# A change to a kernel

A Trainium2 kernel in Tile for eight cores. Each change is traced through the code before it is run; then its result is given, and at the end why.

## The inputs

From the reference program:

~~~python
D_MODEL = 1024
BATCH = 1
SEQ = 1024
DEPTH = 1
ATTN_HEADS = 8
ATTN_KV_HEADS = 2
ATTN_HEAD_DIM = 64
ATTN_GROUP = ATTN_HEADS // ATTN_KV_HEADS
WINDOW = 128
ATTN_BLOCK = WINDOW
ATTN_Q_WIDTH = ATTN_HEADS * ATTN_HEAD_DIM
ATTN_KV_WIDTH = ATTN_KV_HEADS * ATTN_HEAD_DIM
MLSTM_HEADS = 4
MLSTM_QK_DIM = 64
MLSTM_V_DIM = 128
MLSTM_QK_WIDTH = MLSTM_HEADS * MLSTM_QK_DIM
MLSTM_V_WIDTH = MLSTM_HEADS * MLSTM_V_DIM
MLSTM_CHUNK = 128
CONV_WIDTH = 4
D_FF = -(-(8 * D_MODEL) // (3 * 256)) * 256
NORM_EPS = 1e-6
SPLIT_SIZES = (ATTN_Q_WIDTH, ATTN_KV_WIDTH, ATTN_KV_WIDTH,
               2 * MLSTM_QK_WIDTH, MLSTM_V_WIDTH,
               MLSTM_V_WIDTH, MLSTM_HEADS, MLSTM_HEADS,
               D_MODEL, D_MODEL)
IN_WIDTH = sum(SPLIT_SIZES)
kernel_name = "hybrid_swa_sink_alibi_mlstm_gated_swiglu"
_drawn_inputs = setup_float32
def setup_float32(seed: int = 0) -> dict:
    key = jax.random.key(0)
    ks = jax.random.split(key, 20)
    f32 = jnp.float32
    def nrm(k, shape, scale):
        return jax.random.normal(k, shape, f32) * scale
    return {
        "x": nrm(ks[0], (BATCH, SEQ, D_MODEL), 1.0),
        "norm1_g": 1.0 + nrm(ks[1], (DEPTH, D_MODEL), 0.02),
        "w_in": nrm(ks[2], (DEPTH, D_MODEL, IN_WIDTH), D_MODEL ** -0.5),
        "conv_w": nrm(ks[3], (DEPTH, CONV_WIDTH, 2 * MLSTM_QK_WIDTH), CONV_WIDTH ** -0.5),
        "conv_b": nrm(ks[4], (DEPTH, 2 * MLSTM_QK_WIDTH), 0.01),
        "i_bias": nrm(ks[5], (DEPTH, MLSTM_HEADS), 0.1),
        "f_bias": jnp.linspace(3.0, 6.0, MLSTM_HEADS, dtype=f32)[None, :] + nrm(ks[6], (DEPTH, MLSTM_HEADS), 0.1),
        "mlstm_norm_g": 1.0 + nrm(ks[7], (DEPTH, MLSTM_V_WIDTH), 0.02),
        "attn_sinks": nrm(ks[8], (DEPTH, ATTN_HEADS), 0.5),
        "w_attn_branch": nrm(ks[9], (DEPTH, ATTN_Q_WIDTH, D_MODEL), ATTN_Q_WIDTH ** -0.5),
        "w_mlstm_branch": nrm(ks[10], (DEPTH, MLSTM_V_WIDTH, D_MODEL), MLSTM_V_WIDTH ** -0.5),
        "w_out": nrm(ks[11], (DEPTH, D_MODEL, D_MODEL), D_MODEL ** -0.5),
        "norm2_g": 1.0 + nrm(ks[12], (DEPTH, D_MODEL), 0.02),
        "w_ffn_gate": nrm(ks[13], (DEPTH, D_MODEL, D_FF), D_MODEL ** -0.5),
        "w_ffn_up": nrm(ks[14], (DEPTH, D_MODEL, D_FF), D_MODEL ** -0.5),
        "w_ffn_down": nrm(ks[15], (DEPTH, D_FF, D_MODEL), D_FF ** -0.5),
        "final_norm_g": 1.0 + nrm(ks[16], (D_MODEL,), 0.02),
    }
def setup_float32(seed=0):
    import zlib
    import numpy as np
    out = dict(_drawn_inputs(seed))
    spreads = {}
    factors = {'norm1_g': 3.939,
     'conv_b': 30.729,
     'i_bias': 64.0,
     'mlstm_norm_g': 8.0,
     'attn_sinks': 32.361,
     'norm2_g': 4.062,
     'final_norm_g': 8.167}
    for name, (base, spread) in spreads.items():
        noise = np.random.default_rng([zlib.crc32(name.encode()), seed]).standard_normal(out[name].shape)
        drawn = base * np.exp(spread * noise) if base else spread * noise
        out[name] = __import__('jax').numpy.asarray(drawn.astype(out[name].dtype))
    for name, factor in factors.items():
        out[name] = (out[name] * factor).astype(out[name].dtype)
    return out
def setup_inputs():
    return {k: jnp.asarray(v).astype(jnp.bfloat16) for k, v in setup_float32(0).items()}
~~~

## The kernel

This version passes the check below. Parts that the changes do not touch are left out, as marked.

~~~python
import numpy as np
import ml_dtypes
import concourse.bass as bass
from concourse import mybir
from concourse.libnrt import PhysicalAddress, get_dma_mask_from_physical, logical_to_physical_core_id
BF = mybir.dt.bfloat16
F32 = mybir.dt.float32
ACT = mybir.ActivationFunctionType
OP = mybir.AluOpType
POOL = mybir.EngineType.Pool
GROUPS = [list(range(8))]
EPS = 1e-6
P = 128
def input_shard_spec():
    return {
        "w_ffn_gate": (None, None, "hbm"),
        "w_ffn_up": (None, None, "hbm"),
        "w_ffn_down": (None, "hbm", None),
    }
def phys_of_rank(arm, r):
    lg = arm.logical - arm.logical % 8 + r
    return logical_to_physical_core_id(lg, arm.node_id_4 & 1, trn_type="TRN2")
def xfer(arm, r, src, dst, sem, mask):
    pa = PhysicalAddress.from_phys(phys_of_rank(arm, r))
    return bass.RemoteDMATransfer(dma_engine_mask=mask, srcs=[src],
                                  dsts=[bass.Dst(dst, rid=pa.rid, pnc=pa.pnc, write_sem=sem.sem)])
def split_masks(arm, ranks):
    me = arm.pa.phys
    free = 0xffff
    per = 16 // len(ranks)
    order = sorted(ranks, key=lambda r: bin(get_dma_mask_from_physical(me, phys_of_rank(arm, r))).count("1"))
    res = {}
    for r in order:
        m = get_dma_mask_from_physical(me, phys_of_rank(arm, r)) & free
        bits = [e for e in range(16) if m >> e & 1][:per]
        assert len(bits) == per
        res[r] = sum(1 << e for e in bits)
        free &= ~res[r]
    return res
NRING = 9
FREE = 2
def const_arrays():
    i = np.arange(P)
    dist = i[:, None] - np.arange(2 * P)[None, :] + P
    cb = np.zeros((P, 3 * P), np.float32)
    cb[:, 0:P] = np.eye(P)
    cb[:, P:2 * P] = np.where(i[:, None] <= i[None, :], 0.0, -1e30)
    cb[:, 2 * P:] = np.roll(np.eye(P), 64, axis=1)
    ad = np.zeros((8, P, 2 * P), np.float32)
    for c in range(8):
        ok = (dist >= 0) & (dist < P) & ((c > 0) | (np.arange(2 * P)[None, :] >= P))
        ad[c] = np.where(ok, -dist, -1e30)
    tb = np.zeros((8, 64), np.float32)
    for c in range(8):
        for s in range(8):
            j = 7 - s
            tb[c, s] = 1.0 if j < c else 0.0
            tb[c, 8 + s] = 0.0 if j < c else -1e30
        tb[c, 16] = 0.0 if c == 0 else 1.0 / 16
        for h in range(8):
            tb[c, 24 + h] = 2.0 ** -((h + 4 * (c % 2)) % 8 + 1)
# ... lines 62 to 66 left out
    b = ml_dtypes.bfloat16
    return cb.astype(b), ad.astype(b), tb, sel.astype(b)
def kernel(tc, ins, outs):
    nc = tc.nc
    cb_np, ad_np, tb_np, sel_np = const_arrays()
    cb_d, ad_d, tb_d, sel_d = (nc.inline_tensor(a, name=n) for a, n in (
        (cb_np, "cst_b"), (ad_np, "cst_ad"), (tb_np, "cst_tb"), (sel_np, "cst_sel")))
    V, S, G, PE, SP = nc.vector, nc.scalar, nc.gpsimd, nc.tensor, nc.sync
    I32 = mybir.dt.int32
    ET = mybir.EngineType
    with tc.sbuf_pool(name="sb", bufs=1) as sb, tc.sbuf_pool(name="wr", bufs=NRING) as wr, \
            tc.psum_pool(name="ps", bufs=8) as psp, \
            tc.manual_schedule(engines={ET.PE, ET.DVE, ET.Activation, ET.Pool, ET.SP}):
        SHARE = {"dw": "t0", "prT": "t0", "pr": "t1",
                 "xs": "tgt", "wT": "t4", "ob": "t4", "xt": "t5", "ds_": "t5", "pr": "t1", "num": "t6", "fR": "t6", "nl": "t7", "xg": "t7", "zm": "t8", "bs": "gR", "uN": "t12", "xr": "t12", "qT": "t13", "osb": "t13", "scw": "t14", "oT": "t14", "jk": "t15", "dgf2": "t15", "mq": "t16", "hT": "t16", "xo": "xo", "dgf": "t17", "dgr": "t17", "sc": "t10", "hf_": "t10", "cv": "t11", "hh": "t11", "th": "t9"}
        def T(name, shape, dt=BF):
            return sb.tile(shape, dt, name=name, tag=SHARE.get(name, name))
        def PS(name, dt=F32):
            return psp.tile([P, 512 if dt == F32 else 1024], dt, name=name, tag="ps")
        def rsqrt16(name, x, n, fill=()):
            y, b = T(name + "_y", [P, n], F32), T(name + "_b", [P, n], F32)
            fill = list(fill)
            def gap():
                if fill:
                    fill.pop(0)()
            V.tensor_scalar(out=y[:].bitcast(I32), in0=x.bitcast(I32), scalar1=-0.5, scalar2=float(0x5f3759df), op0=OP.mult, op1=OP.add)
            gap()
            for c in (3.0, 12.0):
                if n == 1:
                    V.tensor_scalar(out=b[:], in0=y[:], scalar1=y[:], scalar2=x, op0=OP.mult, op1=OP.mult)
                else:
                    V.tensor_tensor(out=b[:], in0=y[:], in1=y[:], op=OP.mult)
                    gap()
# ... lines 100 to 103 left out
            assert not fill
            return y
        def after(ins_, dep):
            tc.add_manual_dep(ins_.ins, dep.ins.name, mybir.DependencyInfo(mybir.DependencyClass.Sync, mybir.DependencyReason.DATA), reason="pace")
        X = ins["x"][0]
        W = ins["w_in"][0]
        xo, xt = T("xo", [P, 1024]), T("xt", [3, 1024])
        cb, vec, vcw, vg1 = T("cb", [P, 3 * P]), T("vec", [16, P]), T("vcw", [16, P]), T("vg1", [8, P])
        tb, wif = T("tb", [P, 64], F32), T("wif", [P, 8, 8])
        bif, snk, nsnk = T("bif", [P, 8]), T("snk", [P, 8]), T("nsnk", [P, 8], F32)
        sel, ad = T("sel", [4, 4 * P]), T("ad", [P, 256])
        fgb = T("fgb", [P, 1024])
        stream, depth = [], [2]
        def piece(out, in_):
            i = SP.dma_start(out=out, in_=in_)
            if len(stream) >= FREE + 2:
                after(i, stream[-depth[0]])
            stream.append(i)
            return i
        def wcols(src, lo, n, nk=8, dyn=None, tag="w"):
            t = wr.tile([P, 4096 if tag == "w" else 2048], BF, name=tag, tag=tag, bufs=NRING if tag == "w" else 5)
            v = t[:, 0:nk * n].rearrange("p (k c) -> p k c", k=nk)
            cs = src[:, lo:lo + n] if dyn is None else src[:, bass.ds(dyn, n)]
            cs = cs.rearrange("(k p) c -> p k c", p=P)
            m = nk // 2 if nk * n > 2048 else nk
            return v, [piece(v[:, i:i + m], cs[:, i:i + m]) for i in range(0, nk, m)]
        def mqk_piece(k, n):
            return piece(w_mqk[:, k:k + n], W[k * P:(k + n) * P, 768:1280].rearrange("(k p) c -> p k c", p=P))
        def wrows(src, lo, nk, dyn=None):
            t = wr.tile([P, 4096], BF, name="w", tag="w", bufs=NRING)
            v = t[:, 0:nk * 1024].rearrange("p (k c) -> p k c", k=nk)
            rs_ = (src[lo:lo + nk * P, :] if dyn is None else src[bass.ds(dyn, nk * P), :]).rearrange("(k p) c -> p k c", p=P)
            return v, [piece(v[:, i:min(i + 2, nk)], rs_[:, i:min(i + 2, nk)]) for i in range(0, nk, 2)]
        w_mqk = wr.tile([P, 4096], BF, name="w", tag="w", bufs=NRING)[:].rearrange("p (k c) -> p k c", k=8)
        mqk_piece(0, 2)
        SP.dma_start(out=cb[:, 0:P], in_=cb_d.ap()[:, 0:P])
        SP.dma_start(out=vg1[:], in_=ins["norm1_g"].rearrange("a (k p) -> (a k) p", p=P))
        pa_ = nc.scalar.partition_id()
        S.dma_start(out=xo[:], in_=X[bass.ds(pa_ * P, P), :])
        S.dma_start(out=xt[:], in_=X[bass.ds(((pa_ + 7) % 8) * P + 125, 3), :])
        mqk_piece(2, 2)
        SP.dma_start(out=cb[:, P:3 * P], in_=cb_d.ap()[:, P:3 * P])
        mqk_piece(4, 4)
        SP.dma_start(out=wif[:], in_=W[:, 2304:2312].rearrange("(k p) c -> p k c", p=P))
        pid = nc.sync.partition_id()
        half = pid % 2
        SP.dma_start(out=tb[:], in_=tb_d.ap()[bass.ds(pid, 1), :].broadcast_to([P, 64]))
        other = (pid + 1) % 2
        w_mv = wr.tile([P, 4096], BF, name="w", tag="w", bufs=NRING)[:].rearrange("p (k c) -> p k c", k=8)
        depth[0] = 3
        for k, n in ((0, 2), (2, 2), (4, 4)):
            piece(w_mv[:, k:k + n], W[k * P:(k + n) * P, 1280:1792].rearrange("(k p) c -> p k c", p=P))
        for i, hx in enumerate((half, other)):
            SP.dma_start(out=snk[:, 4 * i:4 * i + 4], in_=ins["attn_sinks"][0:1, bass.ds(hx * 4, 4)].broadcast_to([P, 4]))
        SP.dma_start(out=ad[:], in_=ad_d.ap()[bass.ds(pid, 1), :, :].rearrange("a p c -> (a p) c"))
        w_kv, _ = wcols(W, 512, 256, tag="wh")
        depth[0] = 2
        w_q, _ = wcols(W, 0, 256, dyn=half * 256, tag="wh")
        w_mo, _ = wcols(W, 0, 256, dyn=half * 256 + 1792, tag="wh")
        w_ga, _ = wcols(W, 0, 512, dyn=half * 512 + 2312)
        w_gm, _ = wcols(W, 0, 512, dyn=half * 512 + 3336)
        depth[0] = 3
        w_at = []
        for hx in (half, other):
            w_at.append(wr.tile([P, 2048], BF, name="wh", tag="wh", bufs=5)[:].rearrange("p (k c) -> p k c", k=4))
            for i, hy in enumerate((half, other)):
                rows = ins["w_attn_branch"][0][bass.ds(hy * 256, 256), bass.ds(hx * 512, 512)].rearrange("(k p) c -> p k c", p=P)
                if i == 0:
                    piece(w_at[-1][:, 0:2], rows)
                else:
                    stream[-1] = SP.dma_start(out=w_at[-1][:, 2:4], in_=rows)
        w_ml = [wcols(ins["w_mlstm_branch"][0], 0, 512, nk=4, dyn=hx * 512, tag="wh")[0] for hx in (half, other)]
        w_o = [wrows(ins["w_out"][0], 0, 4, dyn=hx * 512)[0] for hx in (half, other)]
        ident, maskT, swp = cb[:, 0:P], cb[:, P:2 * P], cb[:, 2 * P:3 * P]
        trib, onesb, onesf = T("trib", [P, P]), T("onesb", [P, P]), T("onesf", [P, P], F32)
        sct, stS = T("sct", [P, 8], F32), T("stS", [P, 258])
        rsc, ra = T("rsc", [P, 8, 8], F32), T("ra", [P, 8, 258])
        ro = T("ro", [P, 8, 1024])
        va = T("va", [P, 4, 132])
        rQ, kr = T("rQ", [P, 2, P]), T("kr", [P, P])
        rTo = T("rTo", [P, 256])
        rTA, rTM = T("rTA", [P, 4, P]), T("rTM", [P, 4, P])
        rR = T("rR", [P, P], F32)
        rF, rD = T("rF", [P, 8, P]), T("rD", [P, 1024])
        rU, rKV = T("rU", [P, 8, P]), T("rKV", [P, 3 * P])
        wsrc = T("wsrc", [P, 512])
        V.memset(wsrc[:], 0.0)
        V.memset(onesf[:], 1.0)
        V.memset(onesb[:], 1.0)
        V.memset(rsc[:], 0.0)
        V.memset(ra[:], 0.0)
        V.memset(va[:, :, 128:132], 1.0)
        pv_ = nc.vector.partition_id()
        half_v, other_v = pv_ % 2, (pv_ + 1) % 2
        warm = T("warm", [P, 1], F32)
        S.activation(out=warm[:], in_=onesf[:, 0:1], func=ACT.Softplus)
        G.dma_start(out=vcw[:], in_=ins["conv_w"][0].rearrange("a (k p) -> (a k) p", p=P))
        G.dma_start(out=bif[:, 0:4], in_=ins["i_bias"][0:1, :].broadcast_to([P, 4]))
        G.dma_start(out=bif[:, 4:8], in_=ins["f_bias"][0:1, :].broadcast_to([P, 4]))
        G.dma_start(out=vec[0:4, :], in_=ins["conv_b"].rearrange("a (k p) -> (a k) p", p=P))
        G.dma_start(out=vec[12:16, :], in_=ins["mlstm_norm_g"].rearrange("a (k p) -> (a k) p", p=P))
        G.dma_start(out=vec[4:12, :], in_=ins["norm2_g"].rearrange("a (k p) -> (a k) p", p=P))
        with tc.collective(replica_groups=GROUPS, shared_outs=[rU[:], rQ[:], rTo[:], rKV[:], rsc[:], ra[:], ro[:], rTA[:], rTM[:], rF[:], rR[:], rD[:]], sems=21) as cc:
            s_u, s_to, s_q, s_kv, s_sc, s_state, s_ta, s_tm, s_f, s_r, s_d, *sg = cc.sems
            sg, sl = sg[:7], sg[7:]
            loc, sent = [], []
            def settle(lag):
                while len(sent) > lag:
                    slot, n, src = sent.pop(0)
                    if n:
                        cc.wait_inc(slot, n, acquire_for_writing=[src], block_collective=True)
                        continue
                    for arm in tc.SwitchCoreId([POOL], n=256):
                        if arm.logical % 8 < 7:
                            cc.wait_inc(slot, 2 * (7 - arm.logical % 8), acquire_for_writing=[src], block_collective=True)
            def begin(n, src):
                settle(2)
                loc.append(sl[len(loc) % 3])
                sent.append((loc[-1], n, src))
            def pair_send(src, dst, sem):
                begin(16, src)
                for arm in tc.SwitchCoreId([POOL], n=256):
                    cc.remote_dma_fused([xfer(arm, arm.logical % 8 ^ 1, src, dst, sem, 0xffff)], local_sem=loc[-1])
                cc.wait_inc(sem, 16, acquire=[dst])
            def all_send(src, dst, sem):
                begin(14, src)
                for arm in tc.SwitchCoreId([POOL], n=256):
                    rk = arm.logical % 8
                    others = [r for r in range(8) if r != rk]
                    ms = split_masks(arm, others)
                    cc.remote_dma_fused([xfer(arm, r, src, dst[:, 7 - rk], sem, ms[r]) for r in others], local_sem=loc[-1])
                cc.wait_inc(sem, 14, acquire=[dst[:]])
            def later_send(src, dst, sem):
                settle(2)
                slot = sl[len(loc) % 3]
                loc.append(slot)
                sent.append((slot, None, src))
                for arm in tc.SwitchCoreId([POOL], n=256):
                    rk = arm.logical % 8
                    ms = split_masks(arm, [r for r in range(8) if r != rk])
                    if rk < 7:
                        cc.remote_dma_fused([xfer(arm, r, src, dst[:, 7 - rk], sem, ms[r]) for r in range(rk + 1, 8)], local_sem=slot)
                    if rk:
                        cc.wait_inc(sem, 2 * rk, acquire=[dst[:]])
            def next_send(src, dst, sem):
                begin(8, src)
                for arm in tc.SwitchCoreId([POOL], n=256):
                    r = (arm.logical % 8 + 1) % 8
                    m = get_dma_mask_from_physical(arm.pa.phys, phys_of_rank(arm, r))
                    bits = [e for e in range(16) if m >> e & 1][:8]
                    assert len(bits) == 8
                    cc.remote_dma_fused([xfer(arm, r, src, dst, sem, sum(1 << e for e in bits))], local_sem=loc[-1])
                cc.wait_inc(sem, 8, acquire=[dst])
            G.tensor_scalar(out=trib[:], in0=maskT, scalar1=0.0, scalar2=None, op0=OP.is_ge)
            G.dma_start(out=sel[:], in_=sel_d.ap())
# ... lines 259 to 266 left out
            def warm_pe(n):
                for _ in range(n):
                    PE.matmul(pwarm[:], lhsT=wsrc[:, 0:P], rhs=wsrc[:], start=True, stop=True)
# ... lines 270 to 278 left out
            def dw_build(E, t):
                for j in range(4):
                    E.tensor_scalar(out=dw[:, 4 * j + t], in0=ident, scalar1=cwc[:, 4 * j + t:4 * j + t + 1], scalar2=None, op0=OP.mult)
            pu = {}
            def x_t(x_, c):
                pu[c] = [PS("pu", BF) for _ in range(2)]
                for k in range(8):
                    PE.transpose(pu[c][k // 4][:, (k % 4) * P:(k % 4 + 1) * P], x_[:, k * P:(k + 1) * P], ident)
            def u_out(a):
                V.tensor_tensor(out=uT[:, 4 * a:4 * a + 4, P:2 * P], in0=pu[1][a][:, 0:512].rearrange("p (q t) -> p q t", q=4),
                                in1=g1[:, 4 * a:4 * a + 4].unsqueeze(2).to_broadcast([P, 4, P]), op=OP.mult)
            y, b_ = T("y", [P, 4], F32), T("b_", [P, 4], F32)
            MAGIC = float(0x5f3759df)
            def chain(E, c, flag, np_=P):
                x1, y1, b1 = ms[0:np_, c:c + 1], y[0:np_, c:c + 1], b_[0:np_, c:c + 1]
                yield E.tensor_scalar(out=x1, in0=ss[0:np_, c:c + 1], scalar1=1.0 / 1024, scalar2=EPS, op0=OP.mult, op1=OP.add)
                yield E.tensor_scalar(out=y1.bitcast(I32), in0=x1.bitcast(I32), scalar1=-0.5, scalar2=MAGIC, op0=OP.mult, op1=OP.add)
                for k in (3.0, 12.0):
                    yield E.tensor_scalar(out=b1, in0=y1, scalar1=y1, scalar2=x1, op0=OP.mult, op1=OP.mult)
                    yield E.tensor_scalar(out=y1, in0=b1, scalar1=k, scalar2=y1, op0=OP.subtract, op1=OP.mult)
                yield E.tensor_scalar(out=rt[:] if c == 3 else rs[:, c:c + 1], in0=y1, scalar1=flag, scalar2=None, op0=OP.mult)
            rt, dgt, dgf = T("rt", [3, 1], F32), T("dgt", [3, 3], F32), T("dgf", [P, P], F32)
            NT = P + 3
# ... lines 302 to 308 left out
            def dw1(E, t, j):
                E.tensor_scalar(out=dw[:, 4 * j + t], in0=ident, scalar1=cwc[:, 4 * j + t:4 * j + t + 1], scalar2=None, op0=OP.mult)
# ... lines 311 to 325 left out
            def dw_act(t, js):
                for j in js:
                    S.activation(out=dw[:, 4 * j + t], in_=ident, func=ACT.Copy, scale=cwc[:, 4 * j + t:4 * j + t + 1])
# ... lines 329 to 332 left out
            def mqk_mm(t, ks):
                for k in ks:
                    PE.matmul(pm[t // 2][:, (t % 2) * NT:(t % 2 + 1) * NT], lhsT=w_mqk[:, k, t * P:(t + 1) * P], rhs=uT[:, k, 125:256],
                              start=k == 0 and t % 2 == 0, stop=k == 7 and t % 2 == 1)
            def mqk_out(a, lo, hi):
                V.tensor_tensor(out=mq[:, 2 * a:2 * a + 2, lo:hi], in0=pm[a][:, 0:2 * NT].rearrange("p (a t) -> p a t", a=2)[:, :, lo:hi],
                                in1=rep[:, 125 + lo:125 + hi].unsqueeze(1).to_broadcast([P, 2, hi - lo]), op=OP.mult)
# ... lines 340 to 368 left out
            def mv_mm(ks):
                for k in ks:
                    PE.matmul(pmv[:], lhsT=uo(k), rhs=w_mv[:, k], start=k == 0, stop=k == 7)
# ... lines 372 to 391 left out
            def bias_build(E, hs):
                for h in hs:
                    E.tensor_scalar(out=bs[:, h], in0=ad[:], scalar1=tb[:, 24 + h:25 + h], scalar2=None, op0=OP.mult)
# ... lines 395 to 410 left out
            def conv_mm(t):
                for j in range(4):
                    PE.matmul(pcv[t][:, 0:P], lhsT=dw[:, 4 * j + t], rhs=mq[:, t, j:j + P], start=j == 0, stop=j == 3)
            def conv_th(t):
                S.activation(out=th[:, t], in_=pcv[t][:, 0:P], func=ACT.Tanh, scale=0.5, bias=hb[:, t:t + 1])
            def conv_cv(t):
                S.activation(out=cv[:, t], in_=pcv[t][:, 0:P], func=ACT.Identity, bias=cbias[:, t:t + 1])
            def conv_qk(t):
                V.scalar_tensor_tensor(out=qk[:, t:t + 2], in0=th[:, t:t + 2], scalar=1.0, in1=cv[:, t:t + 2], op0=OP.add, op1=OP.mult)
# ... lines 420 to 511 left out
            def dgw_build(g, js):
                for j in js:
                    V.tensor_scalar(out=dgw[:, g, j], in0=ident, scalar1=ws[:, g, 1 + j:2 + j], scalar2=None, op0=OP.mult)
# ... lines 515 to 525 left out
            def softmax(hs):
                for h in hs:
                    V.tensor_tensor_reduce(out=sc[:, h], in0=SC(h), in1=bs[:, h], scale=-1.0, scalar=nsnk[:, h:h + 1], op0=OP.add, op1=OP.min, accum_out=nmx[:, h:h + 1])
                    S.activation(out=pr[:, h], in_=sc[:, h], func=ACT.Exp, scale=-1.0, bias=nmx[:, h:h + 1], accum_out=den[:, h:h + 1])
            tgA, tgM = T("tgA", [P, 2, 4, P]), T("tgM", [P, 2, 4, P])
            pgt = {}
            def gate_mm(b, wg, a, ts=(0, 1), cs=(0, 1), ks=range(8)):
                if ts[0] == 0 and cs[0] == 0:
                    pgt[b, a] = PS("pgt")
                for t in ts:
                    for c in cs:
                        u = (uN, rU)[c]
                        for k in ks:
                            PE.matmul(pgt[b, a][:, t * 256 + c * P:t * 256 + (c + 1) * P], lhsT=wg[:, k, (2 * a + t) * P:(2 * a + t + 1) * P], rhs=u[:, k], start=k == 0, stop=k == 7)
            def gate_k(b, wg, a, ks):
                if ks[0] == 0:
                    pgt[b, a] = PS("pgt")
                for t in range(2):
                    for c, u in enumerate((uN, rU)):
                        for k in ks:
                            PE.matmul(pgt[b, a][:, t * 256 + c * P:t * 256 + (c + 1) * P], lhsT=wg[:, k, (2 * a + t) * P:(2 * a + t + 1) * P], rhs=u[:, k],
                                      start=k == 0 and t == 0 and c == 0, stop=k == 7 and t == 1 and c == 1)
            def gate_act(b, a):
                S.activation(out=(tgA, tgM)[b][:, :, 2 * a:2 * a + 2].rearrange("p c t x -> p t c x"), in_=pgt[b, a][:].rearrange("p (t c x) -> p t c x", t=2, c=2), func=ACT.Tanh, scale=0.5)
            sc_ps = {a: PS("asc") for a in (0, 2, 1, 3)}
            SC = lambda h: sc_ps[2 * (h % 2) + h // 4][:, (h // 2 % 2) * 256:(h // 2 % 2 + 1) * 256]
            def scores(hs):
                for h in hs:
                    o, c = 64 * (h % 2), (0 if h % 2 == h // 4 else P)
                    for hf, src in enumerate((rKV, kv)):
                        PE.matmul(SC(h)[:, hf * P:(hf + 1) * P], lhsT=(qT[o:o + 64, 0, h // 2] if h < 4 else rQ[o:o + 64, h // 2 - 2]), rhs=src[o:o + 64, (c if hf else P - c):(c if hf else P - c) + P], start=True, stop=True)
# ... lines 557 to 602 left out
            def hh_half(i):
                hs = bass.ds((half_v, other_v)[i] * 2, 2)
                V.scalar_tensor_tensor(out=hh[:, hs], in0=(to[:, 0], rTo[:])[i].rearrange("p (h v) -> p h v", h=2), scalar=1.0,
                                       in1=num[:, hs, 0:P], op0=OP.add, op1=OP.mult)
# ... lines 607 to 630 left out
            def branch_mm(w, src, hx):
                py = PS("py")
                for t in range(4):
                    for k in range(4):
                        PE.matmul(py[:, t * P:(t + 1) * P], lhsT=w[hx][:, k, t * P:(t + 1) * P], rhs=src[:, k], start=k == 0, stop=k == 3)
                return py
            def branch_out(py, b, hx, dst):
                V.scalar_tensor_tensor(out=dst[:, 4 * hx:4 * hx + 4], in0=tgv[b][hx], scalar=1.0,
                                       in1=py[:].rearrange("p (t c) -> p t c", t=4), op0=OP.add, op1=OP.mult)
            def z_add(hx):
                V.tensor_tensor(out=z[:, 4 * hx:4 * hx + 4], in0=z[:, 4 * hx:4 * hx + 4], in1=zm[:, 4 * hx:4 * hx + 4], op=OP.add)
# ... lines 642 to 665 left out
            ym1 = branch_mm(w_ml, hT, 1)
            branch_out(ym1, 1, 1, zm)
            z_add(1)
            px = [PS("px") for _ in range(3)]
            xc = (slice(0, 512), slice(512, 768), slice(768, 1024))
            s2 = T("s2", [P, 2], F32)
            x2b, fR = T("x2b", [P, 1024]), T("fR", [P, 8, P])
            pf = [PS("pf", BF) for _ in range(4)]
            pfk = lambda k: pf[k // 2][:, (k % 2) * P:(k % 2 + 1) * P]
            r0, dgf2 = T("r0", [P, 1], F32), T("dgf2", [P, 2, P])
            def out_mm(a, ks):
                for k in ks:
                    PE.matmul(px[a][:, 0:xc[a].stop - xc[a].start], lhsT=z[:, k], rhs=w_o[k // 4][:, k % 4, xc[a]], start=k == 0, stop=k == 7)
            def x2_out(a, lo=0, hi=None):
                hi = hi or xc[a].stop - xc[a].start
                cs = slice(xc[a].start + lo, xc[a].start + hi)
                V.tensor_tensor(out=x2b[:, cs], in0=px[a][:, lo:hi], in1=xo[:, cs], op=OP.add)
            def x2_t(ks):
                for k in ks:
                    PE.transpose(pfk(k), x2b[:, k * P:(k + 1) * P], ident)
            for a in range(3):
                out_mm(a, range(4))
# ... lines 688 to 698 left out
            for k in range(4):
                S.activation(out=fR[:, k], in_=pfk(k), func=ACT.Copy, scale=g2[:, k:k + 1])
            x2_t((4, 5))
            S.activation(out=junk[:, 0:512], in_=x2b[:, 0:512], func=ACT.Square, accum_out=s2[:, 0:1])
            S.activation(out=junk[:, 512:1024], in_=x2b[:, 512:1024], func=ACT.Square, accum_out=s2[:, 1:2])
            def fR_out(k):
                V.tensor_tensor(out=fR[:, k:k + 2], in0=pf[k // 2][:, 0:256].rearrange("p (t c) -> p t c", t=2), in1=g2[:, k:k + 2].unsqueeze(2).to_broadcast([P, 2, P]), op=OP.mult)
            widths = (512, 512, 384)
            wg_t, off = [], 0
            for n in widths:
                wg_t.append((wcols(ins["w_ffn_gate"][0], off, n)[0], wcols(ins["w_ffn_up"][0], off, n)[0]))
                depth[0] = 2 + len(wg_t) // 2
                off += n
            wd_t = [wrows(ins["w_ffn_down"][0], 512 * i, nk)[0] for i, nk in enumerate((4, 4, 3))]
            SP.dma_start(out=fgb[:], in_=ins["final_norm_g"].rearrange("(a f) -> a f", a=1).broadcast_to([P, 1024]))
            hf_ = T("hf_", [P, 11, 256])
            rf2 = [T("rf2", [P, P], F32), rR]
            def ffn_mm(p_, w, nt, src):
                for t in range(nt):
                    for k in range(8):
                        PE.matmul(p_[:, t * P:(t + 1) * P], lhsT=w[:, k, t * P:(t + 1) * P], rhs=src[:, k], start=k == 0, stop=k == 7)
            def ffn_rep(r_):
                prp = PS("prp")
                V.tensor_scalar(out=dgf2[:, 0], in0=ident, scalar1=r_, scalar2=None, op0=OP.mult)
                V.scalar_tensor_tensor(out=dgf2[:, 1], in0=ident, scalar=r_, in1=dgf2[:, 0], op0=OP.mult, op1=OP.subtract)
                for i in range(2):
                    PE.matmul(prp[:, 0:P], lhsT=onesb[:], rhs=dgf2[:, i], start=i == 0, stop=i == 1)
                S.activation(out=rf2[0][:], in_=prp[:, 0:P], func=ACT.Copy, scale=1.0 / 16)
            def ffn_act(i, c, p1, p2):
                n = widths[i]
                nt = n // P
                v3 = lambda t: t[:, 0:n].rearrange("p (t c) -> p t c", t=nt)
                r4 = rf2[c][:].unsqueeze(1).to_broadcast([P, nt, P])
                gR = sb.tile([P, 512], F32, name="gR", bufs=1)
                sgt, uR = sb.tile([P, 512], BF, name="sgt", bufs=2), sb.tile([P, 512], BF, name="uR", bufs=2)
                V.tensor_tensor(out=v3(gR), in0=v3(p1), in1=r4, op=OP.mult)
                S.activation(out=sgt[:, 0:n], in_=gR[:, 0:n], func=ACT.Silu)
                V.tensor_tensor(out=v3(uR), in0=v3(p2), in1=r4, op=OP.mult)
                V.tensor_tensor(out=hf_[:, 4 * i:4 * i + nt, c * P:(c + 1) * P], in0=v3(uR), in1=v3(sgt), op=OP.mult)
            def ffn_up(i, c, src):
                p1, p2 = PS("p1"), PS("p2")
                ffn_mm(p1, wg_t[i][0], widths[i] // P, src)
                ffn_mm(p2, wg_t[i][1], widths[i] // P, src)
                ffn_act(i, c, p1, p2)
            p1, p2 = PS("p1"), PS("p2")
            def p1_k(ks, p_=p1, w=wg_t[0][0]):
                for k in ks:
                    for t in range(4):
                        PE.matmul(p_[:, t * P:(t + 1) * P], lhsT=w[:, k, t * P:(t + 1) * P], rhs=fR[:, k], start=k == 0 and t == 0, stop=k == 7 and t == 3)
            p1_k((0, 1))
            fR_out(4)
            x2_t((6, 7))
            fR_out(6)
            pair_send(fR[:], rF[:], s_f)
            p1_k(range(2, 8))
            V.tensor_tensor(out=r0[:], in0=s2[:, 0:1], in1=s2[:, 1:2], op=OP.add)
            V.tensor_scalar(out=r0[:], in0=r0[:], scalar1=1.0 / 1024, scalar2=EPS, op0=OP.mult, op1=OP.add)
            r2 = rsqrt16("r2", r0[:], 1)
            p1_k(range(8), p2, wg_t[0][1])
            ffn_rep(r2[:])
            pair_send(rf2[0][:], rR[:], s_r)
            ffn_act(0, 0, p1, p2)
            p1, p2 = PS("p1"), PS("p2")
            ffn_mm(p1, wg_t[0][0], 4, rF)
            ffn_mm(p2, wg_t[0][1], 4, rF)
            ffn_act(0, 1, p1, p2)
            ffn_up(1, 0, fR)
            ffn_up(1, 1, rF)
            ffn_up(2, 1, rF)
            ffn_up(2, 0, fR)
            def down(c, a, p_, stop):
                for ft in range(11):
                    PE.matmul(p_[:], lhsT=hf_[:, ft, c * P:(c + 1) * P], rhs=wd_t[ft // 4][:, ft % 4, a * 512:(a + 1) * 512], start=ft == 0, stop=stop and ft == 10)
            pdp, pdo = [PS("pdn") for _ in range(2)], [PS("pdn") for _ in range(2)]
            ds_ = T("ds_", [P, 1024])
            for a in range(2):
                down(1, a, pdp[a], True)
            V.tensor_copy(out=ds_[:, 0:512], in_=pdp[0][:])
            S.copy(out=ds_[:, 512:1024], in_=pdp[1][:])
            pair_send(ds_[:], rD[:], s_d)
            settle(0)
            warm4 = T("warm4", [P, 1], F32)
            S.activation(out=warm4[:], in_=onesf[:, 0:1], func=ACT.Sqrt)
            s3, e3, r3 = T("s3", [P, 3], F32), T("e3", [P, 1], F32), T("r3", [P, 1], F32)
            xg, ob, xr = T("xg", [P, 1024]), T("ob", [P, 1024]), T("xr", [P, 512], F32)
            xs = T("xs", [P, 2, 256], F32)[:, 0]
            V.tensor_tensor(out=xr[:], in0=x2b[:, 0:512], in1=rD[:, 0:512], op=OP.add)
            V.tensor_tensor(out=xs, in0=x2b[:, 512:768], in1=rD[:, 512:768], op=OP.add)
            down(0, 0, pdo[0], True)
            V.tensor_tensor(out=xr[:], in0=pdo[0][:], in1=xr[:], op=OP.add)
            S.activation(out=junk[:, 0:512], in_=xr[:], func=ACT.Square, accum_out=s3[:, 0:1])
            V.tensor_tensor(out=xg[:, 0:512], in0=xr[:], in1=fgb[:, 0:512], op=OP.mult)
            pq2 = (pdo[1], PS("pdn"))
            for i in range(2):
                cs = slice(512 + 256 * i, 768 + 256 * i)
                if i:
                    PE.matmul(pq2[i][:, 0:256], lhsT=ident, rhs=x2b[:, cs], start=True, stop=False)
                    PE.matmul(pq2[i][:, 0:256], lhsT=ident, rhs=rD[:, cs], start=False, stop=False)
                for ft in range(11):
                    PE.matmul(pq2[i][:, 0:256], lhsT=hf_[:, ft, 0:P], rhs=wd_t[ft // 4][:, ft % 4, cs], start=ft == 0 and i == 0, stop=ft == 10)
                xi = pq2[1][:, 0:256] if i else xs
                if i == 0:
                    V.tensor_tensor(out=xs, in0=pq2[0][:, 0:256], in1=xs, op=OP.add)
                S.activation(out=junk[:, cs], in_=xi, func=ACT.Square, accum_out=s3[:, i + 1:i + 2])
                if i == 0:
                    V.tensor_tensor(out=e3[:], in0=s3[:, 0:1], in1=s3[:, 1:2], op=OP.add)
                    V.tensor_scalar(out=e3[:], in0=e3[:], scalar1=1.0 / 1024, scalar2=EPS, op0=OP.mult, op1=OP.add)
                else:
                    S.activation(out=r3[:], in_=s3[:, 2:3], func=ACT.Sqrt, scale=1.0 / 1024, bias=e3[:])
                V.tensor_tensor(out=xg[:, cs], in0=xi, in1=fgb[:, cs], op=OP.mult)
            V.reciprocal(out=r3[:], in_=r3[:])
            V.tensor_scalar(out=ob[:], in0=xg[:], scalar1=r3[:], scalar2=None, op0=OP.mult)
            order = (1, 2, 4, 3, 5, 6, 7)
            for arm in tc.SwitchCoreId([POOL], n=256):
                rk = arm.logical % 8
                m = get_dma_mask_from_physical(arm.pa.phys, phys_of_rank(arm, 0)) if rk else 0
                if rk:
                    cc.remote_dma_fused([xfer(arm, 0, ob[:], ro[:, rk], sg[rk - 1], m)])
                else:
                    for r in order:
                        cc.wait_inc(sg[r - 1], bin(get_dma_mask_from_physical(phys_of_rank(arm, r), arm.pa.phys)).count("1"), acquire=[ro[:, r]])
        oo = outs[0][0].rearrange("(r p) c -> p r c", p=128)
        for arm in tc.SwitchCoreId([ET.SP], n=256):
            if arm.logical % 8 == 0:
                SP.dma_start(out=oo[:, 0], in_=ob[:])
                for r in order:
                    SP.dma_start(out=oo[:, r], in_=ro[:, r])
~~~

## The check

Each version is built for the chip and then run in the instruction-level simulator with its race detector on. The run must end, and the outputs must be finite and agree with the reference within bounds. A version can fail by a data race, a semaphore race, a deadlock, NaN or inf, wrong values, a read of memory that it has not written, or a refusal by the build. The simulator fills memory that was never written with NaN and refuses most reads of bytes that still belong to an earlier tile. Tile gives a tile its slot at its first write; tiles of one tag take their slots in the order in which the code first writes them, while other ready work may be reordered; a deadlock over slots is found when the kernel is built.

## Change 1, to the kernel above

~~~diff
--- before.py
+++ after.py
@@ -15,7 +15,7 @@
     return {
         "w_ffn_gate": (None, None, "hbm"),
         "w_ffn_up": (None, None, "hbm"),
-        "w_ffn_down": (None, "hbm", None),
+        "w_ffn_down": (None, None, "hbm"),
     }
 def phys_of_rank(arm, r):
     lg = arm.logical - arm.logical % 8 + r
@@ -78,7 +78,7 @@
             tc.psum_pool(name="ps", bufs=8) as psp, \
             tc.manual_schedule(engines={ET.PE, ET.DVE, ET.Activation, ET.Pool, ET.SP}):
         SHARE = {"dw": "t0", "prT": "t0", "pr": "t1",
-                 "xs": "tgt", "wT": "t4", "ob": "t4", "xt": "t5", "ds_": "t5", "pr": "t1", "num": "t6", "fR": "t6", "nl": "t7", "xg": "t7", "zm": "t8", "bs": "gR", "uN": "t12", "xr": "t12", "qT": "t13", "osb": "t13", "scw": "t14", "oT": "t14", "jk": "t15", "dgf2": "t15", "mq": "t16", "hT": "t16", "xo": "xo", "dgf": "t17", "dgr": "t17", "sc": "t10", "hf_": "t10", "cv": "t11", "hh": "t11", "th": "t9"}
+                 "xs": "t13", "X2": "t5", "R2": "t14", "warm4": "warm2", "wT": "t4", "ob": "t4", "xt": "t5", "ds_": "t5", "pr": "t1", "num": "t6", "fR": "t6", "nl": "t7", "xg": "t7", "zm": "t8", "bs": "gR", "uN": "t12", "xr": "t12", "qT": "t13", "osb": "t13", "scw": "t14", "oT": "t14", "jk": "t15", "dgf2": "t15", "mq": "t16", "hT": "t16", "xo": "xo", "dgf": "t17", "dgr": "t17", "sc": "t10", "hf2": "t10", "F2": "t0", "cv": "t11", "hh": "t11", "th": "t9"}
         def T(name, shape, dt=BF):
             return sb.tile(shape, dt, name=name, tag=SHARE.get(name, name))
         def PS(name, dt=F32):
@@ -112,7 +112,7 @@
         tb, wif = T("tb", [P, 64], F32), T("wif", [P, 8, 8])
         bif, snk, nsnk = T("bif", [P, 8]), T("snk", [P, 8]), T("nsnk", [P, 8], F32)
         sel, ad = T("sel", [4, 4 * P]), T("ad", [P, 256])
-        fgb = T("fgb", [P, 1024])
+        fgb = T("fgb", [P, 512])
         stream, depth = [], [2]
         def piece(out, in_):
             i = SP.dma_start(out=out, in_=in_)
@@ -178,13 +178,13 @@
         trib, onesb, onesf = T("trib", [P, P]), T("onesb", [P, P]), T("onesf", [P, P], F32)
         sct, stS = T("sct", [P, 8], F32), T("stS", [P, 258])
         rsc, ra = T("rsc", [P, 8, 8], F32), T("ra", [P, 8, 258])
-        ro = T("ro", [P, 8, 1024])
+        ro = T("ro", [P, 8, 2, 258], F32)
         va = T("va", [P, 4, 132])
         rQ, kr = T("rQ", [P, 2, P]), T("kr", [P, P])
         rTo = T("rTo", [P, 256])
         rTA, rTM = T("rTA", [P, 4, P]), T("rTM", [P, 4, P])
         rR = T("rR", [P, P], F32)
-        rF, rD = T("rF", [P, 8, P]), T("rD", [P, 1024])
+        rF, rX, rH = T("rF", [P, 8, P]), T("rX", [P, 512]), T("rH", [P, 2, 11, P])
         rU, rKV = T("rU", [P, 8, P]), T("rKV", [P, 3 * P])
         wsrc = T("wsrc", [P, 512])
         V.memset(wsrc[:], 0.0)
@@ -203,9 +203,8 @@
         G.dma_start(out=vec[0:4, :], in_=ins["conv_b"].rearrange("a (k p) -> (a k) p", p=P))
         G.dma_start(out=vec[12:16, :], in_=ins["mlstm_norm_g"].rearrange("a (k p) -> (a k) p", p=P))
         G.dma_start(out=vec[4:12, :], in_=ins["norm2_g"].rearrange("a (k p) -> (a k) p", p=P))
-        with tc.collective(replica_groups=GROUPS, shared_outs=[rU[:], rQ[:], rTo[:], rKV[:], rsc[:], ra[:], ro[:], rTA[:], rTM[:], rF[:], rR[:], rD[:]], sems=21) as cc:
-            s_u, s_to, s_q, s_kv, s_sc, s_state, s_ta, s_tm, s_f, s_r, s_d, *sg = cc.sems
-            sg, sl = sg[:7], sg[7:]
+        with tc.collective(replica_groups=GROUPS, shared_outs=[rU[:], rQ[:], rTo[:], rKV[:], rsc[:], ra[:], ro[:], rTA[:], rTM[:], rF[:], rR[:], rX[:], rH[:]], sems=19) as cc:
+            s_u, s_to, s_q, s_kv, s_sc, s_state, s_ta, s_tm, s_f, s_r, s_x, s_h0, s_h1, s_h2, s_e, s_o, *sl = cc.sems
             loc, sent = [], []
             def settle(lag):
                 while len(sent) > lag:
@@ -709,9 +708,15 @@
                 wg_t.append((wcols(ins["w_ffn_gate"][0], off, n)[0], wcols(ins["w_ffn_up"][0], off, n)[0]))
                 depth[0] = 2 + len(wg_t) // 2
                 off += n
-            wd_t = [wrows(ins["w_ffn_down"][0], 512 * i, nk)[0] for i, nk in enumerate((4, 4, 3))]
-            SP.dma_start(out=fgb[:], in_=ins["final_norm_g"].rearrange("(a f) -> a f", a=1).broadcast_to([P, 1024]))
-            hf_ = T("hf_", [P, 11, 256])
+            wd_t = [wr.tile([P, 4096], BF, name="w", tag="w", bufs=NRING)[:].rearrange("p (k c) -> p k c", k=8) for _ in range(3)]
+            wd = lambda ft: wd_t[ft // 8][:, ft % 8]
+            for lo in (0, 4, 8, 11, 15, 16, 20):
+                n = {0: 4, 4: 4, 8: 3, 11: 4, 15: 1, 16: 4, 20: 2}[lo]
+                row = (half if lo < 11 else other) * 1408 + (lo if lo < 11 else lo - 11) * P
+                piece(wd_t[lo // 8][:, lo % 8:lo % 8 + n], ins["w_ffn_down"][0][bass.ds(row, n * P), :].rearrange("(k p) c -> p k c", p=P))
+            SP.dma_start(out=fgb[:], in_=ins["final_norm_g"].rearrange("(a f) -> a f", a=1)[:, bass.ds(half * 512, 512)].broadcast_to([P, 512]))
+            hf2, F2, R2, X2 = T("hf2", [P, 2, 11, P]), T("F2", [P, 2, 8, P]), T("R2", [P, 2, P], F32), T("X2", [P, 2, 512])
+            slot = (half_v, other_v)
             rf2 = [T("rf2", [P, P], F32), rR]
             def ffn_mm(p_, w, nt, src):
                 for t in range(nt):
@@ -724,22 +729,28 @@
                 for i in range(2):
                     PE.matmul(prp[:, 0:P], lhsT=onesb[:], rhs=dgf2[:, i], start=i == 0, stop=i == 1)
                 S.activation(out=rf2[0][:], in_=prp[:, 0:P], func=ACT.Copy, scale=1.0 / 16)
-            def ffn_act(i, c, p1, p2):
+            def ffn_act(i, r_, dst, p1, p2):
                 n = widths[i]
                 nt = n // P
                 v3 = lambda t: t[:, 0:n].rearrange("p (t c) -> p t c", t=nt)
-                r4 = rf2[c][:].unsqueeze(1).to_broadcast([P, nt, P])
+                r4 = r_.unsqueeze(1).to_broadcast([P, nt, P])
                 gR = sb.tile([P, 512], F32, name="gR", bufs=1)
                 sgt, uR = sb.tile([P, 512], BF, name="sgt", bufs=2), sb.tile([P, 512], BF, name="uR", bufs=2)
                 V.tensor_tensor(out=v3(gR), in0=v3(p1), in1=r4, op=OP.mult)
                 S.activation(out=sgt[:, 0:n], in_=gR[:, 0:n], func=ACT.Silu)
                 V.tensor_tensor(out=v3(uR), in0=v3(p2), in1=r4, op=OP.mult)
-                V.tensor_tensor(out=hf_[:, 4 * i:4 * i + nt, c * P:(c + 1) * P], in0=v3(uR), in1=v3(sgt), op=OP.mult)
-            def ffn_up(i, c, src):
+                V.tensor_tensor(out=dst, in0=v3(uR), in1=v3(sgt), op=OP.mult)
+            def hf_first(c):
+                return hf2[:].rearrange("p c f t -> p (c f) t")[:, bass.ds(slot[c] * 11, 4)]
+            def to_slot(c, f_, r_, x_):
+                V.tensor_copy(out=F2[:].rearrange("p c k t -> p (c k) t")[:, bass.ds(slot[c] * 8, 8)], in_=f_)
+                V.tensor_copy(out=R2[:].rearrange("p c t -> p (c t)")[:, bass.ds(slot[c] * P, P)], in_=r_)
+                V.tensor_copy(out=X2[:].rearrange("p c t -> p (c t)")[:, bass.ds(slot[c] * 512, 512)], in_=x_)
+            def ffn_up(i, c):
                 p1, p2 = PS("p1"), PS("p2")
-                ffn_mm(p1, wg_t[i][0], widths[i] // P, src)
-                ffn_mm(p2, wg_t[i][1], widths[i] // P, src)
-                ffn_act(i, c, p1, p2)
+                ffn_mm(p1, wg_t[i][0], widths[i] // P, F2[:, c])
+                ffn_mm(p2, wg_t[i][1], widths[i] // P, F2[:, c])
+                ffn_act(i, R2[:, c], hf2[:, c, 4 * i:4 * i + widths[i] // P], p1, p2)
             p1, p2 = PS("p1"), PS("p2")
             def p1_k(ks, p_=p1, w=wg_t[0][0]):
                 for k in ks:
@@ -757,69 +768,70 @@
             p1_k(range(8), p2, wg_t[0][1])
             ffn_rep(r2[:])
             pair_send(rf2[0][:], rR[:], s_r)
-            ffn_act(0, 0, p1, p2)
+            begin(16, x2b[:])
+            for arm in tc.SwitchCoreId([POOL], n=256):
+                lo = 512 * (1 - arm.logical % 2)
+                cc.remote_dma_fused([xfer(arm, arm.logical % 8 ^ 1, x2b[:, lo:lo + 512], rX[:], s_x, 0xffff)], local_sem=loc[-1])
+            cc.wait_inc(s_x, 16, acquire=[rX[:]])
+            ffn_act(0, rf2[0][:], hf_first(0), p1, p2)
+            to_slot(0, fR[:], rf2[0][:], x2b[:, bass.ds(half_v * 512, 512)])
             p1, p2 = PS("p1"), PS("p2")
             ffn_mm(p1, wg_t[0][0], 4, rF)
             ffn_mm(p2, wg_t[0][1], 4, rF)
-            ffn_act(0, 1, p1, p2)
-            ffn_up(1, 0, fR)
-            ffn_up(1, 1, rF)
-            ffn_up(2, 1, rF)
-            ffn_up(2, 0, fR)
-            def down(c, a, p_, stop):
-                for ft in range(11):
-                    PE.matmul(p_[:], lhsT=hf_[:, ft, c * P:(c + 1) * P], rhs=wd_t[ft // 4][:, ft % 4, a * 512:(a + 1) * 512], start=ft == 0, stop=stop and ft == 10)
-            pdp, pdo = [PS("pdn") for _ in range(2)], [PS("pdn") for _ in range(2)]
-            ds_ = T("ds_", [P, 1024])
-            for a in range(2):
-                down(1, a, pdp[a], True)
-            V.tensor_copy(out=ds_[:, 0:512], in_=pdp[0][:])
-            S.copy(out=ds_[:, 512:1024], in_=pdp[1][:])
-            pair_send(ds_[:], rD[:], s_d)
+            to_slot(1, rF[:], rR[:], rX[:])
+            ffn_act(0, rR[:], hf_first(1), p1, p2)
+            epsc = T("epsc", [P, 1], F32)
+            V.memset(epsc[:], EPS)
+            V.memset(ro[:, 0, 0, 256:258], 0.0)
+            ffn_up(1, 0)
+            ffn_up(2, 0)
+            pair_send(hf2[:, 0], rH[:, 0], s_h0)
+            ffn_up(1, 1)
+            pair_send(hf2[:, 1, 0:8], rH[:, 1, 0:8], s_h1)
+            def down(c, p_, lo, n, first=True):
+                for ft in range(22):
+                    src = (hf2, rH)[ft // 11][:, c, ft % 11]
+                    PE.matmul(p_[:, 0:n], lhsT=src, rhs=wd(ft)[:, lo:lo + n], start=first and ft == 0, stop=ft == 21)
+            def row_out(c, lo, n, x_, i):
+                S.activation(out=junk[:, lo:lo + n], in_=x_, func=ACT.Square, accum_out=ro[:, 0, c, 256 + i:257 + i])
+                V.tensor_tensor(out=ro[:, 0, c, lo // 2:(lo + n) // 2].bitcast(BF), in0=x_, in1=fgb[:, lo:lo + n], op=OP.mult)
+            def gather_send(c, sem):
+                for arm in tc.SwitchCoreId([POOL], n=256):
+                    rk = arm.logical % 8
+                    if rk:
+                        cc.remote_dma_fused([xfer(arm, 0, ro[:, 0, c], ro[:, rk, c], sem, get_dma_mask_from_physical(arm.pa.phys, phys_of_rank(arm, 0)))])
+            r4 = T("r4", [P, 2, 4], F32)
+            oo = outs[0][0].rearrange("(q c p) n -> p q c n", p=128, c=2)
+            def finish(c, sem):
+                of = wr.tile([P, 4096], BF, name="w", tag="w", bufs=NRING)[:].rearrange("p (q a f) -> p q a f", q=4, a=2)
+                for arm in tc.SwitchCoreId([POOL, ET.DVE, ET.Activation, ET.SP], n=256):
+                    if arm.logical % 8:
+                        continue
+                    n = sum(bin(get_dma_mask_from_physical(phys_of_rank(arm, r), arm.pa.phys)).count("1") for r in range(1, 8))
+                    cc.wait_inc(sem, n, acquire=[ro[:, 1:8, c]])
+                    V.tensor_reduce(out=r4[:, c], in_=ro[:, :, c, 256:258].rearrange("p (q a) f -> p q a f", a=2), axis=mybir.AxisListType.XY, op=OP.add)
+                    S.activation(out=r4[:, c], in_=r4[:, c], func=ACT.Sqrt, scale=1.0 / 1024, bias=epsc[:])
+                    V.reciprocal(out=r4[:, c], in_=r4[:, c])
+                    for q in range(4):
+                        V.tensor_scalar(out=of[:, q], in0=ro[:, 2 * q:2 * q + 2, c, 0:256].bitcast(BF), scalar1=r4[:, c, q:q + 1], scalar2=None, op0=OP.mult)
+                        SP.dma_start(out=oo[:, q, c], in_=of[:, q].rearrange("p a f -> p (a f)"))
+            pE, pO = PS("pdn"), [PS("pdn") for _ in range(2)]
+            xr, xs = T("xr", [P, 512], F32), T("xs", [P, 256], F32)
+            down(0, pE, 0, 512)
+            V.tensor_tensor(out=xr[:], in0=pE[:], in1=X2[:, 0], op=OP.add)
+            row_out(0, 0, 512, xr[:], 0)
+            gather_send(0, s_e)
+            ffn_up(2, 1)
+            pair_send(hf2[:, 1, 8:11], rH[:, 1, 8:11], s_h2)
             settle(0)
             warm4 = T("warm4", [P, 1], F32)
             S.activation(out=warm4[:], in_=onesf[:, 0:1], func=ACT.Sqrt)
-            s3, e3, r3 = T("s3", [P, 3], F32), T("e3", [P, 1], F32), T("r3", [P, 1], F32)
-            xg, ob, xr = T("xg", [P, 1024]), T("ob", [P, 1024]), T("xr", [P, 512], F32)
-            xs = T("xs", [P, 2, 256], F32)[:, 0]
-            V.tensor_tensor(out=xr[:], in0=x2b[:, 0:512], in1=rD[:, 0:512], op=OP.add)
-            V.tensor_tensor(out=xs, in0=x2b[:, 512:768], in1=rD[:, 512:768], op=OP.add)
-            down(0, 0, pdo[0], True)
-            V.tensor_tensor(out=xr[:], in0=pdo[0][:], in1=xr[:], op=OP.add)
-            S.activation(out=junk[:, 0:512], in_=xr[:], func=ACT.Square, accum_out=s3[:, 0:1])
-            V.tensor_tensor(out=xg[:, 0:512], in0=xr[:], in1=fgb[:, 0:512], op=OP.mult)
-            pq2 = (pdo[1], PS("pdn"))
-            for i in range(2):
-                cs = slice(512 + 256 * i, 768 + 256 * i)
-                if i:
-                    PE.matmul(pq2[i][:, 0:256], lhsT=ident, rhs=x2b[:, cs], start=True, stop=False)
-                    PE.matmul(pq2[i][:, 0:256], lhsT=ident, rhs=rD[:, cs], start=False, stop=False)
-                for ft in range(11):
-                    PE.matmul(pq2[i][:, 0:256], lhsT=hf_[:, ft, 0:P], rhs=wd_t[ft // 4][:, ft % 4, cs], start=ft == 0 and i == 0, stop=ft == 10)
-                xi = pq2[1][:, 0:256] if i else xs
-                if i == 0:
-                    V.tensor_tensor(out=xs, in0=pq2[0][:, 0:256], in1=xs, op=OP.add)
-                S.activation(out=junk[:, cs], in_=xi, func=ACT.Square, accum_out=s3[:, i + 1:i + 2])
-                if i == 0:
-                    V.tensor_tensor(out=e3[:], in0=s3[:, 0:1], in1=s3[:, 1:2], op=OP.add)
-                    V.tensor_scalar(out=e3[:], in0=e3[:], scalar1=1.0 / 1024, scalar2=EPS, op0=OP.mult, op1=OP.add)
-                else:
-                    S.activation(out=r3[:], in_=s3[:, 2:3], func=ACT.Sqrt, scale=1.0 / 1024, bias=e3[:])
-                V.tensor_tensor(out=xg[:, cs], in0=xi, in1=fgb[:, cs], op=OP.mult)
-            V.reciprocal(out=r3[:], in_=r3[:])
-            V.tensor_scalar(out=ob[:], in0=xg[:], scalar1=r3[:], scalar2=None, op0=OP.mult)
-            order = (1, 2, 4, 3, 5, 6, 7)
-            for arm in tc.SwitchCoreId([POOL], n=256):
-                rk = arm.logical % 8
-                m = get_dma_mask_from_physical(arm.pa.phys, phys_of_rank(arm, 0)) if rk else 0
-                if rk:
-                    cc.remote_dma_fused([xfer(arm, 0, ob[:], ro[:, rk], sg[rk - 1], m)])
-                else:
-                    for r in order:
-                        cc.wait_inc(sg[r - 1], bin(get_dma_mask_from_physical(phys_of_rank(arm, r), arm.pa.phys)).count("1"), acquire=[ro[:, r]])
-        oo = outs[0][0].rearrange("(r p) c -> p r c", p=128)
-        for arm in tc.SwitchCoreId([ET.SP], n=256):
-            if arm.logical % 8 == 0:
-                SP.dma_start(out=oo[:, 0], in_=ob[:])
-                for r in order:
-                    SP.dma_start(out=oo[:, r], in_=ro[:, r])
+            finish(0, s_e)
+            down(1, pO[0], 0, 256)
+            V.tensor_tensor(out=xs[:], in0=pO[0][:, 0:256], in1=X2[:, 1, 0:256], op=OP.add)
+            row_out(1, 0, 256, xs[:], 0)
+            PE.matmul(pO[1][:, 0:256], lhsT=ident, rhs=X2[:, 1, 256:512], start=True, stop=False)
+            down(1, pO[1], 256, 256, False)
+            row_out(1, 256, 256, pO[1][:, 0:256], 1)
+            gather_send(1, s_o)
+            finish(1, s_o)
~~~

### Trace

1. Hunks in order.
   - Shard spec: `w_ffn_down` is cut by columns.
   - `SHARE`: `xs`→t13, `X2`→t5, `R2`→t14, `hf2`→t10, `F2`→t0, `warm4`→warm2.
   - `fgb` shrinks to 512 columns.
   - `ro` becomes [P,8,2,258] F32. `rD` goes, `rX` and `rH` come.
   - `sems=19`, with new names.
   - `wd_t` becomes three [P,8,512] tiles, loaded in seven pieces.
   - `ffn_act` takes its scale and destination as arguments.
   - `to_slot` orders row blocks by core parity.
   - New sends: `x2b`, three of `hf2`, two gathers.
   - The tail is replaced by `down`, `row_out`, `gather_send` and `finish`.

2. Semaphores. The unpack names s_u, s_to, s_q, s_kv, s_sc, s_state, s_ta, s_tm, s_f, s_r, s_x, s_h0, s_h1, s_h2, s_e, s_o: 16. 19 − 16 = 3 for `sl`, as `sl[len(loc) % 3]` needs. `begin` calls `settle(2)`, so at most two earlier sends are open when a slot is reused, and the third-last has been waited for. The outer name `slot = (half_v, other_v)` does not reach `settle` or `later_send`, which bind their own local `slot`.

3. Down weights. D_FF is 2816, a half is 1408 = 11·128. Pieces: lo 0 → tile 0 [0:4], row half·1408; 4 → tile 0 [4:8]; 8 → tile 1 [0:3]; 11 → tile 1 [3:7], row other·1408; 15 → tile 1 [7:8], +512; 16 → tile 2 [0:4], +640; 20 → tile 2 [4:6], +1152, ending at +1408. All ft 0..21 are written and no piece crosses a tile. `down` takes `(hf2, rH)[ft // 11]`, so own features meet own rows and the partner's meet the other rows. This rests on shard index = core parity, whose mapping is not printed; before, gate and down only had to agree with each other. `half` is already the parity that selects columns, so nothing printed contradicts it.

4. Ring "w", 9 slots. First writes: mqk, mv, ga, gm, two w_o, six gate/up, three wd = 15, then `of` twice. Tiles 10 to 15 take the slots of the first six, whose last readers are no later than `out_mm`. The two `of` tiles can take the slots of the first gate and up tiles, last read by `ffn_mm(..., rF)`, long before `finish`. No cycle.

5. Parity layout. On an even core `slot[0]` = 0: `F2[:,0]` is own, `F2[:,1]` the partner's. On an odd core `slot[0]` = 1: own goes to `F2[:,1]`. So c is always row block 2q+c on both cores. `hf_first` starts at slot·11, four blocks, at most 11+4 ≤ 22. F2 starts at 8 with 8 of 16, R2 at 128 of 256, X2 at 512 of 1024; each maximum fits. Are both halves written before `ffn_up(1, 0)`? `to_slot(1, ...)` and `ffn_act(0, rR...)` stand before it, so F2, R2 and blocks 0:4 of both hf2 halves are filled.

6. Residual. A core of parity p sends columns 512·(1−p), which is the receiver's own half. An even core receives columns 0:512 of the odd block and stores them in X2[:,1]. `to_slot(0)` stores own columns half_v·512. X2, `fgb` (half·512) and the down columns agree.

7. Sources in flight. `pair_send(hf2[:, 0])` is followed by writes to hf2[:,1,4:8]; `pair_send(hf2[:, 1, 0:8])` by writes to hf2[:,1,8:11]. Both are disjoint. The three rH parts cover 0:11 of both c: `rH[:, 0]`, then 0:8 and 8:11 of c=1. `down(0)` stands after s_h0's wait and `down(1)` after s_h2's.

8. Shared tags. Could R2 overwrite a tile that a send still reads? Attention and mLSTM sends lie in left-out lines, but they precede `s_f`. At the start of the x2b send at least s_f and s_r lie behind them, and `settle(2)` leaves only those two. R2's first write comes after that `begin`. F2 replaces dw/prT (4096 B, like dw's 16·128·2); X2 fits xt's 2048 B; hf2 equals hf_ at 5632 B. xr and xs reuse early tiles.

9. Space per partition: ro +128, fgb −1024, rD −2048, rX +1024, rH +5632, about +3.7 KiB before removed tiles. The total cannot be formed because of left-out tiles, but the ring is 94,208 B and the visible rest looks well short of 208 KiB.

10. PSUM. pE and pO[0] start at ft 0 and stop at ft 21. pO[1] starts with the identity matmul (start=True), and `first=False` then accumulates: correct under the Trainium skill's PSUM first_mm rule. Each new group has a bank of its own and [128,512] F32 fits. pE, pO and the p1/p2 of `ffn_up(2, 1)` take slots at first write in code order, each evacuated by DVE or ACT before anything remote holds it.

11. ro columns. `row_out(0, 0, 512, ..., 0)` writes F32 columns 0:256 through the bitcast and 256; column 257 of c=0 is zeroed by the memset. For c=1, lo 0 writes 0:128 and 256, lo 256 writes 128:256 and 257. No NaN remains in 258 columns. A remote write at (rk, 1) may land while (rk, 0) is read; the bytes are disjoint.

12. Gather count. Each sender raises s_e by its mask's popcount, and core 0 waits for the sum over r=1..7 with sender first in `get_dma_mask_from_physical`, matching the sender's call. Only the full sum passes, and s_o is separate. No local semaphore is taken, but `ro[:, 0, c]` is never rewritten after its send.

13. `finish`. The reduce input is [P,4,2,2] with XY into [P,4], F32. Sqrt uses scale 1/1024 and bias epsc, written earlier; then reciprocal. The output for q reads ranks 2q, 2q+1 as column halves a=0,1 and writes `oo[:, q, c]`, rows (2q+c)·128. Engines and memories are legal: DVE in SBUF, DMA from SBUF.

14. Deadlock? Core 0 blocks Pool, DVE and ACT in `finish(0, s_e)`. Its s_h0, s_h1 and s_h2 sends all stand before that, so core 1 gets what it needs for `gather_send(0)`. Other pairs are independent of core 0. `finish(1)` needs peers' down(1), which wait for nothing core 0 sends later.

15. Weighing: no step ended in a fault. Unseen risks are the shard index, the size-changing bitcast on a strided slice, and tiles first written inside a core arm. The riskiest new access is the read of `ro[:, :, c, 256:258]`, closed by `cc.wait_inc(sem, n, acquire=[ro[:, 1:8, c]])` and the memset of columns 256:258. The forecast is a pass.

Verdict before the run: it passes the check (chance of passing: 72 in 100).

### Result

The version passed the check.

## Why change 1 passed

A near version produced NaN or inf:

~~~text
concourse.bass_interp.WorkerFailure: Worker process crashed during simulation: 4 (exit code 1)
Worker 4 raised bass_rust.NonfiniteError: ro_176 has 1 nan elements, 0.0015140503875968993%
~~~

From that version to this one:

~~~diff
--- before.py
+++ after.py
@@ -179,5 +179,5 @@
         sct, stS = T("sct", [P, 8], F32), T("stS", [P, 258])
         rsc, ra = T("rsc", [P, 8, 8], F32), T("ra", [P, 8, 258])
-        ro = T("ro", [P, 8, 2, 516])
+        ro = T("ro", [P, 8, 2, 258], F32)
         va = T("va", [P, 4, 132])
         rQ, kr = T("rQ", [P, 2, P]), T("kr", [P, P])
@@ -783,5 +783,5 @@
             epsc = T("epsc", [P, 1], F32)
             V.memset(epsc[:], EPS)
-            V.memset(ro[:, 0, 0, 512:516], 0.0)
+            V.memset(ro[:, 0, 0, 256:258], 0.0)
             ffn_up(1, 0)
             ffn_up(2, 0)
@@ -794,6 +794,6 @@
                     PE.matmul(p_[:, 0:n], lhsT=src, rhs=wd(ft)[:, lo:lo + n], start=first and ft == 0, stop=ft == 21)
             def row_out(c, lo, n, x_, i):
-                S.activation(out=junk[:, lo:lo + n], in_=x_, func=ACT.Square, accum_out=ro[:, 0, c, 512 + 2 * i:514 + 2 * i].bitcast(F32))
-                V.tensor_tensor(out=ro[:, 0, c, lo:lo + n], in0=x_, in1=fgb[:, lo:lo + n], op=OP.mult)
+                S.activation(out=junk[:, lo:lo + n], in_=x_, func=ACT.Square, accum_out=ro[:, 0, c, 256 + i:257 + i])
+                V.tensor_tensor(out=ro[:, 0, c, lo // 2:(lo + n) // 2].bitcast(BF), in0=x_, in1=fgb[:, lo:lo + n], op=OP.mult)
             def gather_send(c, sem):
                 for arm in tc.SwitchCoreId([POOL], n=256):
@@ -810,9 +810,9 @@
                     n = sum(bin(get_dma_mask_from_physical(phys_of_rank(arm, r), arm.pa.phys)).count("1") for r in range(1, 8))
                     cc.wait_inc(sem, n, acquire=[ro[:, 1:8, c]])
-                    V.tensor_reduce(out=r4[:, c], in_=ro[:, :, c, 512:516].bitcast(F32).rearrange("p (q a) f -> p q a f", a=2), axis=mybir.AxisListType.XY, op=OP.add)
+                    V.tensor_reduce(out=r4[:, c], in_=ro[:, :, c, 256:258].rearrange("p (q a) f -> p q a f", a=2), axis=mybir.AxisListType.XY, op=OP.add)
                     S.activation(out=r4[:, c], in_=r4[:, c], func=ACT.Sqrt, scale=1.0 / 1024, bias=epsc[:])
                     V.reciprocal(out=r4[:, c], in_=r4[:, c])
                     for q in range(4):
-                        V.tensor_scalar(out=of[:, q], in0=ro[:, 2 * q:2 * q + 2, c, 0:512], scalar1=r4[:, c, q:q + 1], scalar2=None, op0=OP.mult)
+                        V.tensor_scalar(out=of[:, q], in0=ro[:, 2 * q:2 * q + 2, c, 0:256].bitcast(BF), scalar1=r4[:, c, q:q + 1], scalar2=None, op0=OP.mult)
                         SP.dma_start(out=oo[:, q, c], in_=of[:, q].rearrange("p a f -> p (a f)"))
             pE, pO = PS("pdn"), [PS("pdn") for _ in range(2)]
~~~

The easiest break was one buffer carrying two dtypes. Each `ro` row holds BF16 outputs and F32 sums of squares, and the simulator checks each read of it in the dtype of the view it is read through, which is the declared dtype where, as in `gather_send`, the read takes no bitcast. `ro = T("ro", [P, 8, 2, 258], F32)` keeps this right. The sums are native F32. Two finite BF16 values read as one F32 take sign and exponent from the upper one, so the word is never NaN or inf.

The near version declared `[P, 8, 2, 516]` as BF16 and wrote sums through `ro[:, 0, c, 512 + 2 * i:514 + 2 * i].bitcast(F32)`. The low half of a finite F32 is arbitrary mantissa bits; read as BF16 it can have an all-ones exponent. The message reports 1 NaN at 0.0015140503875968993 %, which is 1/66048, and 66048 = 128 · 516: one slice `ro[:, 0, c]` in BF16. The access was likely the remote copy in `gather_send`, since its operand has exactly that size; the message names no instruction. That this read is judged as BF16 follows from its view: `ro[:, 0, c]` takes no bitcast, so it has the declared dtype. The same bytes are harmless in a copy, so the near failure looks like the checker's alone (not run on a chip).

The gathered count holds too: `n` sums the senders' popcounts, and the `tensor_reduce` of acquired `ro[:, 1:8, c]` waits for it.

The trace in hindsight. The forecast was right. Step 11 came nearest: it proved all 258 columns written, but not that the words stay finite in the dtype of each view that reads them, and step 15 left the bitcast as an unseen risk. Step 14 is false in "Core 0 blocks Pool": that `cc.wait_inc` lacks `block_collective=True`, so it executes nothing; the DVE reduce waits, and ACT waits for its result. Step 9's "about +3.7 KiB" is 128 − 1024 − 2048 + 1024 + 5632 = 3712 B, 3.6 KiB. Step 3 rested on an unprinted shard mapping, and steps 4, 8 and 9 partly on left-out tiles. The pass settles the doubts over shard order, the strided bitcast and tiles first written in an arm, for the simulator.

To carry over. When a change packs BF16 data and F32 words into one buffer, check whether every word is finite in the dtype of each view that reads it: finite BF16 pairs are safe when read as F32, while the low half of an F32 read as BF16 can trip the simulator's NaN check.
